# A change to a kernel

A Trainium2 kernel in Tile. Each change is traced through the code before it is run; then its result is given, and at the end why.

## The inputs

From the reference program:

~~~python
D_MODEL = 1024
BATCH = 1
SEQ = 256
DEPTH = 2
N_HEADS = 16
HEAD_DIM = D_MODEL // N_HEADS
CONV_WIDTH = 31
D_FF = ((8 * D_MODEL // 3) + 127) // 128 * 128
N_EXPERTS = 8
TOP_K = 2
Q_BLOCK = 128
EPS = 1e-6
N_A_LAYERS = (DEPTH + 1) // 2
N_B_LAYERS = DEPTH - N_A_LAYERS
N_DENSE = (DEPTH + 1) // 2
N_MOE = DEPTH // 2
FORGET_BIAS_MEAN = 2.0
N_MIXERS = 2
N_POOL_LAYERS = (DEPTH + 1) // 2
N_ATTN_LAYERS = DEPTH // 2
POOL_WINDOWS = (2, 4, 8, 16)
N_POOL_GROUPS = len(POOL_WINDOWS)
POOL_GC = D_MODEL // N_POOL_GROUPS
HEAD_DIM_2 = 64
N_HEADS_2 = D_MODEL // HEAD_DIM_2
N_KV_HEADS = 4
N_GROUPS = N_HEADS_2 // N_KV_HEADS
WINDOW = 128
BLOCK = 128
QKV_DIM = (N_HEADS_2 + 2 * N_KV_HEADS) * HEAD_DIM_2
D_FF_2 = 2816
CONV_W = 3
RMS_EPS = 1e-6
_drawn_inputs = setup_inputs
def setup_inputs(seed=0):
    out = dict(first_inputs(seed))
    for name, value in second_inputs(seed + 1).items():
        if name != "x":
            out[name + "_2"] = value
    return out
def setup_inputs(seed=0):
    import zlib
    import numpy as np
    out = dict(_drawn_inputs(seed))
    spreads = {}
    factors = {'pool_b_2': 2.817, 'attn_b_qkv_2': 4.136, 'ffn_conv_b_2': 3.291}
    for name, (base, spread) in spreads.items():
        noise = np.random.default_rng([zlib.crc32(name.encode()), seed]).standard_normal(out[name].shape)
        drawn = base * np.exp(spread * noise) if base else spread * noise
        out[name] = jnp.asarray(drawn.astype(out[name].dtype))
    for name, factor in factors.items():
        out[name] = (out[name] * factor).astype(out[name].dtype)
    return out
~~~

## The kernel

This version passes the check below. Parts that the changes do not touch are left out, as marked.

~~~python
import numpy as np
import concourse.bass as bass
import concourse.tile as tile
from concourse import mybir
F32 = mybir.dt.float32
F32R = mybir.dt.float32r
I32 = mybir.dt.int32
AF = mybir.ActivationFunctionType
ALU = mybir.AluOpType
AX = mybir.AxisListType
PSUM = bass.MemoryType.PSUM
P = 128
S = 256
# ... lines 14 to 21 left out
TAPS = 31
HEAD_SCALE = 0.125
# ... lines 24 to 27 left out
HIGH_BUFS = 4
LOW_BUFS = 3
VECS = ["gm0", "gf0", "gkv", "gm1", "gf1", "gfin", "hm0", "hf0", "hm1", "hf1", "hfin"]
# ... lines 31 to 33 left out
CONST_B = [("pb", 8), ("psc", 8), ("bq", 8), ("bk", 2), ("sink", 16),
# ... lines 35 to 52 left out
def unit_plan():
    u = []
    for p in range(4):
        u.append(("conv", "colm", "conv_w_in", 1024 + 256 * p))
        u.append(("conv", "colm", "conv_w_in", 256 * p))
    for p in range(4):
        u.append(("conv", "row", "conv_w_out", 256 * p))
    def ffn(ph, gate, up, g0, u0, down):
        for p in range(NP_FF):
            u.append((ph, "col", gate, g0 + 256 * p))
            u.append((ph, "col", up, u0 + 256 * p))
            if p > 1:
                u.append((ph, "row", down, 256 * (p - 2)))
        for p in (NP_FF - 2, NP_FF - 1):
            u.append((ph, "row", down, 256 * p))
    ffn("ffn", "gate", "up", 0, 0, "down")
    for p in range(4):
        u.append(("att", "col", "w_kvf", 256 * p))
    for what in ATT1:
        if what[0] == "q":
            u.append(("att", "col", "w_q", 256 * int(what[1])))
        elif what[0] == "v":
            u.append(("att", "half", "w_kvf", (4 * int(what[2]), 1024 + 512 * int(what[1]))))
        elif what[0] == "o" and what[-1] != "+":
            u.append(("att", "row", "w_o", 256 * int(what[1])))
    for e in range(NE):
        for c in range(5):
            for w in ("mgate", "mup"):
                for k0 in (0, 4):
                    u.append(("moe", "half", (w, e), (k0, 512 * c)))
            for r in range(2):
                u.append(("moe", "row", ("mdown", e), 512 * c + 256 * r))
        for k0 in (0, 4):
            u.append(("moe", "both", e, (k0, 2560)))
        u.append(("moe", "row", ("mdown", e), 2560))
    u.append(("pool", "pool", "pool", 0))
    ffn("ffa", "in0", "in0", FF, 0, "out0")
    u.append(("at2", "col", "qkv", 1024))
    for what in ATT2:
        if what[0] == "q":
            u.append(("at2", "colq", "qkv", int(what[1])))
        elif what[0] == "v":
            u.append(("at2", "col", "qkv", 1280))
        elif what[0] == "o" and what[-1] != "+":
            u.append(("at2", "rowq", "o2", int(what[1])))
    ffn("ffb", "in1", "in1", FF, 0, "out1")
    return u
PLAN = unit_plan()
def moe_unit(e, c, part):
    return e * EXP_UNITS + 6 * c + part
def moe_order():
    seq = [(e, c) for e in range(NE) for c in range(6)]
    out = []
    for i, (e, c) in enumerate(seq):
# ... lines 107 to 113 left out
BAND = -1
def consumption(phases):
    order = []
    base = {}
    for i, (ph, *_r) in enumerate(PLAN):
        base.setdefault(ph, i)
    for ph in ("conv", "ffn", "att", "moe", "pool", "ffa", "at2", "ffb"):
        if ph not in phases:
            continue
        idx = [i for i, r in enumerate(PLAN) if r[0] == ph]
        if ph == "moe":
            order += [base["moe"] + k for k in moe_order()]
        elif ph == "pool":
            order += [BAND] + idx
        else:
            order += idx
    return order, base
def pack_weights(I):
# ... lines 132 to 143 left out
    ws = np.empty((len(PLAN), P, 2048), np.float32)
    cols = np.concatenate([np.arange(64 * h, 64 * h + 64) for h in QPERM])
    for i, (_ph, kind, name, a) in enumerate(PLAN):
# ... lines 147 to 151 left out
        if kind == "both":
            k0, n0 = a
            for j, w in enumerate((src["mgate", name], src["mup", name])):
# ... lines 155 to 198 left out
def pack_consts(I):
# ... lines 200 to 207 left out
    c.update({
        "gm0": vec(I["mix_norm"][0]), "gf0": vec(I["ffn_norm"][0]), "gkv": vec(I["kv_norm"]),
        "gm1": vec(I["mix_norm"][1]), "gf1": vec(I["ffn_norm"][1]), "gfin": vec(I["final_norm"]),
# ... lines 211 to 216 left out
        "pb": vec(I["pool_b_2"][0]), "psc": vec(I["pool_scale_2"][0]),
# ... lines 218 to 227 left out
    a = np.concatenate([c[n] for n, _ in CONST_A], axis=1)
    b = np.concatenate([c[n] for n, _ in CONST_B], axis=1)
    late = np.concatenate([c[n] for n, _ in CONST_C] + [c["hrow"]], axis=1)
    return np.ascontiguousarray(a), np.ascontiguousarray(b), np.ascontiguousarray(late)
def pack(I):
    I = {k: np.asarray(v) for k, v in I.items()}
    ca, cb, cc = pack_consts(I)
    x = np.ascontiguousarray(I["x"][0].reshape(S, NT, P).transpose(2, 1, 0))
    return {"xt": x, "band": band_constants(), "ca": ca, "cb": cb, "cc": cc, "ws": pack_weights(I)}
class Stream:
    def __init__(self, nc, pools, ws, band, order, native):
        self.nc, self.ws, self.band, self.order, self.native = nc, ws, band, order, native
        self.rawp, self.hp, self.lp = pools
# ... lines 241 to 246 stand in the diff
            return
        t = room
        if t is None:
            t = self.rawp.tile([P, 2048], F32, name="raw")
        else:
            self.beyond.add(i)
        if self.order[i] < 0:
            self.nc.sync.dma_start(out=t[:, 0:BANDS[4]], in_=self.band)
        else:
            self.nc.sync.dma_start(out=t, in_=self.ws[self.order[i]])
        self.raw[i] = t
        self.nload += 1
    def load_halves(self, between):
        for i in range(2):
            self.raw[i] = self.rawp.tile([P, 2048], F32, name="raw")
        for m in range(2):
            for i in range(2):
                w = slice(1024 * m, 1024 * m + 1024)
                self.nc.sync.dma_start(out=self.raw[i][:, w], in_=self.ws[self.order[i], :, w])
# ... lines 266 to 268 left out
    def fill(self):
        while self.nload < len(self.order):
# ... lines 271 to 273 left out
                self.load(self.spare.pop(0))
            else:
                break
    def lend(self, tiles):
        self.spare, self.lent = list(tiles), True
        self.fill()
# ... lines 280 to 301 stand in the diff
            self.nl += 1
        self.fill()
    def cur(self, ahead=0):
        i = self.pos + ahead
        return (self.raw[i], None) if i in self.native else (self.hi[i], self.lo[i])
    def adv(self):
        i = self.pos
        if i in self.native:
            self.raw.pop(i)
        else:
            self.hi.pop(i)
            self.lo.pop(i)
        self.pos += 1
# ... lines 315 to 324 left out
class Builder:
    def __init__(self, tc, A, phases, ctx):
# ... lines 327 to 331 left out
        self.hp = ep(tc.tile_pool(name="hp", bufs=HIGH_BUFS))
        self.lp = ep(tc.tile_pool(name="lp", bufs=LOW_BUFS))
        self.b8 = ep(tc.tile_pool(name="b8", bufs=6))
        self.wk = ep(tc.tile_pool(name="wk", bufs=2))
        self.sm = ep(tc.tile_pool(name="sm", bufs=3))
# ... lines 337 to 340 left out
        self.ca = self.cp.tile([P, NA], F32, name="ca")
        self.cb = self.cp.tile([P, NB], F32, name="cb")
        nv = 8 * len(VECS)
        nc.sync.dma_start(out=self.ca[:, 0:nv], in_=A["ca"][:, 0:nv])
        for b in range(2):
            nc.sync.dma_start(out=self.x[:, 4 * b:4 * b + 4, :], in_=A["xt"][:, 4 * b:4 * b + 4, :])
# ... lines 347 to 352 stand in the diff
        self.ident = self.c("ident")
        self.one = self.c("one")
        self.identr = self.cp.tile([P, P], F32R, name="identr")
        self.cmaskr = self.cp.tile([P, P], F32R, name="cmaskr")
        self.dummy = self.cp.tile([P, 1], F32, name="dummy")
        nc.gpsimd.memset(self.dummy, 0.0)
# ... lines 359 to 361 left out
    def c(self, name, i=0, n=None):
        if name in OFF_A:
            t, (o, w) = self.ca, OFF_A[name]
        elif name in OFF_C:
            t, (o, w) = self.cc, OFF_C[name]
        else:
            t, (o, w) = self.cb, OFF_B[name]
        if n is None:
            return t[:, o:o + w]
        return t[:, o + i:o + i + n]
    def big(self, dt, name):
        return self.b8.tile([P, 2048], dt, name=name, tag="b8")
# ... lines 374 to 381 left out
    def unit_B(self, tag, xs):
        H, L = self.st.cur()
        ps = self.bank(tag)
        for m in range(2):
            o = ps[:, m * S:(m + 1) * S]
            for k in range(NT):
                w = slice(k * 256 + m * P, k * 256 + m * P + P)
                a = slice(k * S, (k + 1) * S)
                if L is None:
# ... lines 391 to 394 left out
    def acc_new(self):
        return [self.bank("acc") for _ in range(4)]
    def unit_down(self, acc, acts, first, last, tiles=range(NT)):
        units = [self.st.cur(i) for i in range(len(acts))]
        for j in tiles:
            o = acc[j // 2][:, (j % 2) * S:(j % 2 + 1) * S]
            for i, (xh, xl) in enumerate(acts):
                H, L = units[i]
                for m in range(2):
                    w = slice(m * 1024 + j * P, m * 1024 + j * P + P)
                    a = slice(m * S, (m + 1) * S)
                    self.mm3(o, H[:, w], L[:, w], xh[:, a], xl[:, a],
                             first and i == 0 and m == 0 and j % 2 == 0, last and i == len(acts) - 1 and m == 1)
    def unit_down_rows(self, acc, acts, last, ts=range(2)):
        units = [self.st.cur(i) for i in range(len(acts))]
        for t in ts:
            for q in range(2):
                for i, (xh, xl) in enumerate(acts):
                    H, L = units[i]
                    for m in range(2):
                        a = slice(m * S + t * P, m * S + t * P + P)
                        w = slice(m * 1024 + q * 512, m * 1024 + q * 512 + 512)
                        self.mm3(acc[2 * t + q], xh[:, a], xl[:, a], H[:, w], L[:, w], False,
# ... lines 418 to 423 left out
    def parts(self):
        t = self.wk.tile([P, 1024], F32R, name="parts", tag="y4", bufs=3)
        return t[:, 0:512], t[:, 512:1024]
    def split(self, src, h, l):
        self.nc.scalar.activation(out=h, in_=src, func=AF.Copy)
        self.nc.vector.tensor_tensor(out=l, in0=src, in1=h.bitcast(F32), op=ALU.subtract)
    def rows(self, t, b):
        return t[:, b * 512:(b + 1) * 512]
    def x2(self, b):
        return self.x[:, 2 * b:2 * b + 2, :].rearrange("p a s -> p (a s)")
# ... lines 434 to 444 left out
    def plus(self, t, u):
        self.nc.vector.tensor_tensor(out=t, in0=t, in1=u, op=ALU.add)
        return t
    def fold(self, t):
        return self.plus(t[:, 0:S], t[:, S:2 * S])
    def rstd(self, ss):
        v = self.sm.tile([P, 2], F32, name="v")
        self.nc.vector.tensor_scalar(v, ss, 1.0 / D, EPS, op0=ALU.mult, op1=ALU.add)
# ... lines 453 to 455 left out
    def rsqrt(self, v, n=2):
# ... lines 457 to 460 left out
        nc.vector.tensor_scalar(y.bitcast(I32), yi, -1, 0x5F3759DF, op0=ALU.mult, op1=ALU.add)
        for _ in range(3):
# ... lines 463 to 471 left out
    def newton(self, v, y, n):
# ... lines 473 to 478 left out
        nc.vector.scalar_tensor_tensor(y2, b, 1.5, y, op0=ALU.add, op1=ALU.mult)
# ... lines 480 to 482 left out
    def bcast_mm(self, r, tag):
        ps = self.bank(tag)
        for t in range(2):
            self.mm(ps[:, t * P:(t + 1) * P], r[:, t:t + 1].to_broadcast([P, P]), self.ident, True, True)
        return ps
    def bcast_out(self, ps, name="rb"):
        rb = self.wk.tile([P, S], F32, name=name, tag="rb")
        self.nc.scalar.activation(out=rb, in_=ps[:, :S], func=AF.Copy)
        return rb
    def rb2(self, rb):
        return rb[:, None, :].to_broadcast([P, 2, S])
    def v2(self, t):
        return t.rearrange("p (a s) -> p a s", a=2)
    def square(self, b):
        sq = self.wk.tile([P, 512], F32, name="sq", tag="w1", bufs=4)
        self.nc.scalar.activation(out=sq, in_=self.x2(b), func=AF.Square)
        return sq
    def gained_h(self, b, gain, xs):
        for j in (2 * b, 2 * b + 1):
            self.nc.scalar.activation(out=xs[0][:, j * S:(j + 1) * S], in_=self.x[:, j, :], func=AF.Copy,
                                      scale=self.c(gain, j, 1))
    def gained_l(self, b, gain, xs):
        for j in (2 * b, 2 * b + 1):
            w = slice(j * S, (j + 1) * S)
            self.nc.vector.scalar_tensor_tensor(xs[1][:, w], self.x[:, j, :], self.c(gain, j, 1),
                                                xs[0][:, w].bitcast(F32), op0=ALU.mult, op1=ALU.subtract)
    def added(self, acc, bias=None):
        def upd(b):
            if bias is None:
                self.nc.vector.tensor_tensor(out=self.x2(b), in0=self.x2(b), in1=acc[b], op=ALU.add)
                return
            for j in (2 * b, 2 * b + 1):
                self.nc.vector.scalar_tensor_tensor(
                    self.x[:, j, :], acc[b][:, (j % 2) * S:(j % 2 + 1) * S],
                    self.c(bias, j, 1), self.x[:, j, :], op0=ALU.add, op1=ALU.add)
        return upd
    def residual(self, upd, gain):
        xs = (self.big(F32R, "xh"), self.big(F32R, "xl")) if gain else None
        sqs = []
        for b in range(4):
            if upd is not None:
                upd(b)
# ... lines 525 to 528 left out
            if b > 1:
                self.plus(sqs[0], sqs[b - 1])
            sqs.append(self.square(b))
        if xs:
            self.gained_l(3, gain, xs)
        total = self.fold(self.plus(sqs[0], sqs[3]))
# ... lines 535 to 538 left out
    def conv(self):
        nc, st = self.nc, self.st
        W = TAPS - 1 + S
        xg = self.big(F32, "xg")
        self.table(AF.Sigmoid)
        sqs = []
        for b in range(4):
            sqs.append(self.square(b))
# ... lines 547 to 549 left out
            if b:
                self.plus(sqs[0], sqs[b])
        total = self.fold(sqs[0])
        xr = self.big(F32, "xr")
        cc = self.big(F32, "cc")
        def emit(fs, n=99):
            while fs and n:
# ... lines 557 to 563 left out
        def diag(p, k0):
            dg = self.big(F32, "dg")
            n = min(8, PE_TAPS[p] - k0)
            def one(k):
                for m in range(2):
                    i = m * n + k
                    nc.scalar.activation(out=dg[:, i * P:(i + 1) * P], in_=self.ident, func=AF.Copy,
                                         scale=self.c("cwdw", (2 * p + m) * TAPS + k0 + k, 1))
# ... lines 572 to 585 left out
        def glu(p, gps, aps, up, m):
            w = slice(m * S, (m + 1) * S)
# ... lines 588 to 594 left out
            nc.scalar.activation(out=t, in_=g, func=AF.Sigmoid, bias=self.c("cbin", 8 + 2 * p + m, 1))
            nc.vector.scalar_tensor_tensor(up[:, m * W + TAPS - 1:(m + 1) * W], a, self.c("cbin", 2 * p + m, 1), t,
                                           op0=ALU.add, op1=ALU.mult)
        def tap_act(p, up, i):
            k = PE_TAPS[p] + i
            d = self.rows(cc, p) if i == 0 else self.wk.tile([P, 512], F32, name="pr", tag=("sg", "us")[i % 2])
            for m in range(2):
                w = self.c("cwdw", (2 * p + m) * TAPS + k, 1)
                o, u = d[:, m * S:(m + 1) * S], up[:, m * W + k:m * W + k + S]
                if i == 0:
                    nc.scalar.activation(out=o, in_=u, func=AF.Identity, scale=w, bias=self.c("cbdw", 2 * p + m, 1))
                else:
                    nc.scalar.activation(out=o, in_=u, func=AF.Copy, scale=w)
            if i:
                nc.gpsimd.tensor_tensor(out=self.rows(cc, p), in0=self.rows(cc, p), in1=d, op=ALU.add)
            if i > 2 or p:
                emit(diags, 1)
        def tap(p, up, m, k):
# ... lines 613 to 617 left out
            else:
                nc.vector.scalar_tensor_tensor(o, u, w, o, op0=ALU.mult, op1=ALU.add)
        def taps_add(p, *banks):
            for ps in banks:
                nc.vector.tensor_tensor(out=self.rows(cc, p), in0=self.rows(cc, p), in1=ps, op=ALU.add)
        def padded():
            up = self.wk.tile([P, 2 * W], F32, name="up", tag="w1", bufs=4)
# ... lines 625 to 633 left out
        def centre(b):
            nc.vector.tensor_tensor(out=self.v2(self.rows(cc, b)), in0=self.v2(self.rows(cc, b)),
                                    in1=self.rb2(mub), op=ALU.subtract)
        def squares(b):
            sq[b] = self.wk.tile([P, 512], F32, name="csq", tag="y4", bufs=3)
            nc.scalar.activation(out=sq[b], in_=self.rows(cc, b), func=AF.Square)
# ... lines 640 to 651 left out
        for p in range(4):
            gps, aps = self.bank("g"), self.bank("g")
            ups.append(padded())
            accs.append([self.bank("acc") for _ in range(2)])
            up = ups[p]
            if p == 0:
# ... lines 658 to 664 left out
                for b in range(4):
                    nc.vector.tensor_tensor(out=self.v2(self.rows(xr, b)), in0=self.v2(self.rows(xg, b)),
                                            in1=self.rb2(rb), op=ALU.mult)
# ... lines 668 to 714 left out
        for b in range(3):
            emit(left[1], 1)
            centre(b)
            squares(b)
# ... lines 719 to 722 left out
        for b in (1, 2):
            nc.gpsimd.tensor_tensor(out=sq[0], in0=sq[0], in1=sq[b], op=ALU.add)
        taps_add(3, lps)
        squares(3)
# ... lines 727 to 729 left out
        for col, t in ((0, self.rows(cc, 3)), (4, sq[3])):
            half = self.wk.tile([P, S], F32, name="half", tag="rb")
            nc.vector.tensor_tensor(out=half, in0=t[:, 0:S], in1=t[:, S:2 * S], op=ALU.add)
# ... lines 733 to 739 left out
        nc.vector.tensor_scalar(v, ss[:, 4:8:2], 1.0 / D, EPS, op0=ALU.mult, op1=ALU.add)
        d2 = self.sm.tile([P, 2], F32, name="dmu2")
        nc.vector.scalar_tensor_tensor(d2, d, -1.0, d, op0=ALU.mult, op1=ALU.mult)
        nc.vector.tensor_tensor(out=v, in0=v, in1=d2, op=ALU.add)
# ... lines 744 to 748 left out
        sh, sl = self.big(F32R, "sh"), self.big(F32R, "sl")
        def low(b):
            nc.vector.tensor_tensor(out=self.rows(sl, b), in0=self.rows(cc, b),
                                    in1=self.rows(sh, b).bitcast(F32), op=ALU.subtract)
        for b in range(4):
            w = self.v2(self.rows(cc, b))
            nc.vector.tensor_tensor(out=w, in0=w, in1=self.rb2(rb[:, 0:S]), op=ALU.mult)
            nc.vector.tensor_tensor(out=w, in0=w, in1=self.rb2(drb[:, 0:S]), op=ALU.subtract)
            for j in (2 * b, 2 * b + 1):
                o = cc[:, j * S:(j + 1) * S]
                nc.scalar.activation(out=o, in_=o, func=AF.Silu, scale=self.c("lng", j, 1),
                                     bias=self.c("lnb", j, 1))
# ... lines 761 to 777 left out
    def ffn(self, xs, total, conv=None, rows=None):
        nc, st = self.nc, self.st
# ... lines 780 to 787 left out
        def convolved(ps, tile0, name):
# ... lines 789 to 794 left out
            for m in range(2):
                nc.scalar.activation(out=o[:, m * S:(m + 1) * S], in_=up[:, m * W:m * W + S], func=AF.Identity,
                                     scale=self.c(f"fw{conv}", 3 * (tile0 + m), 1),
                                     bias=self.c(f"fb{conv}", tile0 + m, 1))
# ... lines 799 to 905 left out
    def gates_rows(self, dram, pair):
        t = self.wk.tile([P, 512], F32, name="ck", tag=("us", "sg")[pair % 2])
        src = dram[2 * pair:2 * pair + 2, :].rearrange("h s -> (h s)")[None, :].to_broadcast([P, 512])
        self.nc.gpsimd.dma_start(out=t, in_=src)
        return t
    def att_scores(self, q, qo, kt, ko, g, bias, top, low, sinks=None):
        nc = self.nc
        w = (slice(0, P), slice(P, 384))
        ss, tops, dens = [], {}, {}
        def score(i):
            half = slice(64 * (i % 2), 64 * (i % 2) + 64)
# ... lines 917 to 920 left out
            ss.append(bias(4 * g + i, ps))
        def maxima(i):
            m = tops[i] = self.sm.tile([P, 2], F32, name="mx", bufs=4)
            for t in range(2):
                yield lambda t=t: nc.vector.tensor_reduce(out=m[:, t:t + 1], in_=ss[i][:, w[t]], op=ALU.max, axis=AX.X,
                                                          negate=sinks is None)
            def last():
                nm = m if sinks is None else top(4 * g + i, m)
                dens[i] = self.softmax_exp(ss[i], nm, None if sinks is None else sinks[:, 4 * g + i:4 * g + i + 1])
            yield last
        def quotients(i):
            d, es = dens[i]
            if es is not None:
                yield lambda: nc.vector.tensor_tensor(out=d, in0=d, in1=es, op=ALU.add)
# ... lines 935 to 940 left out
        for i in range(6):
# ... lines 942 to 947 left out
            while a or b:
# ... lines 949 to 953 left out
    def softmax_exp(self, s, nm, sink):
        nc = self.nc
        d = self.sm.tile([P, 2], F32, name="den", bufs=4)
        for t in range(2):
            w = slice(0, P) if t == 0 else slice(P, 384)
            nc.scalar.activation(out=s[:, w], in_=s[:, w], func=AF.Exp, bias=nm[:, t:t + 1],
                                 accum_out=d[:, t:t + 1])
        es = None
        if sink is not None:
            es = self.sm.tile([P, 2], F32, name="es", bufs=4)
            nc.scalar.activation(out=es, in_=nm, func=AF.Exp, bias=sink)
        return d, es
    def att_transpose(self, s, pt, tag):
# ... lines 967 to 971 left out
        nc.scalar.activation(out=pt, in_=ps[:, 0:384], func=AF.Copy)
    def att_values(self, pts, v, vo):
        ps = self.bank("g")
        for i in range(4):
            half = slice(64 * (i % 2), 64 * (i % 2) + 64)
# ... lines 977 to 982 left out
    def att1(self, upd):
        nc, st = self.nc, self.st
# ... lines 985 to 987 left out
        nc.scalar.activation(out=self.identr, in_=self.ident, func=AF.Copy)
        nc.scalar.activation(out=self.cmaskr, in_=self.c("cmask"), func=AF.Copy)
        kv, total = self.residual(upd, "gkv")
        kt = self.big(F32, "kt")
        v = self.big(F32, "v")
        v3 = v.rearrange("p (t n) -> p t n", t=2)
        mx = (self.big(F32R, "mxh"), self.big(F32R, "mxl"))
        pss = []
        for p in range(4):
            pss.append(self.unit_B("g", kv))
# ... lines 998 to 1020 left out
        def v_unit(c, half):
            if half == 0:
                vps[c] = [self.bank("acc") for _ in range(2)]
# ... lines 1024 to 1026 left out
            if half == 1:
                for t in range(2):
                    nc.scalar.activation(out=v3[:, t, 512 * c:512 * c + 512], in_=vps[c][t], func=AF.Copy,
                                         scale=r[:, t:t + 1])
        def q_unit(g, tag):
# ... lines 1032 to 1034 left out
            nc.vector.scalar_tensor_tensor(self.v2(q), self.v2(ps), HEAD_SCALE, self.rb2(rb),
                                           op0=ALU.mult, op1=ALU.mult)
            return q
        def bias(h, ps):
            for c0 in (0, S):
                self.mm(ps[:, c0:c0 + P], self.identr, self.cmaskr, False, True)
            s = self.wk.tile([P, 384], F32, name="s", tag="w1", bufs=4)
            c = ck[h // 2]
            o = (h % 2) * S
            for t in range(2):
                w = slice(0, P) if t == 0 else slice(P, 384)
                nc.vector.scalar_tensor_tensor(s[:, w], ps[:, w], cq[:, 16 * t + h:16 * t + h + 1],
                                               c[:, o:o + P + t * P], op0=ALU.add, op1=ALU.subtract)
            return s
        def scores(g, q, low):
            out = self.att_scores(q, lambda i: (i // 2) * S, kt, lambda i: (2 * g + i // 2) * S, g, bias, None, low)
# ... lines 1051 to 1055 left out
    def att_core(self, order, q_unit, v_unit, scores, values):
        st = self.st
        q, ss, pts, os, acc = {}, {}, {}, {}, None
        for what in order:
# ... lines 1060 to 1064 left out
            elif what[0] == "q":
                q[g] = q_unit(g, "acc" if acc is None else "g")
# ... lines 1067 to 1073 left out
            elif what[0] == "t":
                pts[g] = []
                for i in range(4):
                    if i % 2 == 0:
                        pair = self.wk.tile([P, 768], F32, name="pt", tag="y4", bufs=3)
                    pt = pair[:, 384 * (i % 2):384 * (i % 2) + 384]
                    self.att_transpose(ss[g][i], pt, "acc" if acc is None else "g")
                    pts[g].append(pt)
# ... lines 1082 to 1084 left out
            else:
                if acc is None:
# ... lines 1087 to 1093 left out
    def ahead(self):
        if not self.loaded:
            self.st.lend([self.big(F32, "ahead") for _ in range(2)])
        self.loaded = True
    def router(self, upd, gather_start):
        nc = self.nc
        self.ahead()
        hh, hl = self.big(F32R, "hh"), self.big(F32R, "hl")
        rw = self.sm.tile([P, 64], F32, name="rwg", bufs=1)
        nc.vector.tensor_tensor(out=rw.rearrange("p (j e) -> p j e", j=8),
                                in0=self.c("rw").rearrange("p (j e) -> p j e", j=8),
                                in1=self.c("gf1")[:, :, None].to_broadcast([P, 8, 8]), op=ALU.mult)
# ... lines 1106 to 1109 left out
        for b in range(4):
            q = b // 2
            if upd is not None:
                upd(b)
# ... lines 1114 to 1122 left out
            for t in range(2):
                sq = self.wk.tile([P, 512], F32, name="sq", tag="w1", bufs=4)
# ... lines 1125 to 1133 left out
        nc.vector.tensor_scalar(v, ss[:, 0:2], 1.0 / D, EPS, op0=ALU.mult, op1=ALU.add)
        nc.vector.scalar_tensor_tensor(v, ss[:, 2:4], 1.0 / D, v, op0=ALU.mult, op1=ALU.add)
        r = self.rsqrt(v)
        lg = self.sm.tile([P, 16], F32, name="lg", bufs=1)
        for t in range(2):
            nc.vector.scalar_tensor_tensor(lg[:, 8 * t:8 * t + 8], lps[:, 8 * t:8 * t + 8], r[:, t:t + 1],
                                           self.c("rb"), op0=ALU.mult, op1=ALU.add)
        def rows(q, t):
            return slice(1024 * t + 512 * q, 1024 * t + 512 * q + 512)
        for q in range(2):
            for t in range(2):
                nc.scalar.activation(out=hh[:, rows(q, t)], in_=hps[t, q], func=AF.Copy, scale=r[:, t:t + 1])
        def low(q):
            for t in range(2):
                w = rows(q, t)
                nc.vector.scalar_tensor_tensor(hl[:, w], hps[t, q], r[:, t:t + 1], hh[:, w].bitcast(F32),
                                               op0=ALU.mult, op1=ALU.subtract)
# ... lines 1151 to 1157 left out
        others, own = l3[:, :, None, :].to_broadcast([P, 2, 8, 8]), l3[:, :, :, None].to_broadcast([P, 2, 8, 8])
        nc.vector.tensor_tensor(out=m8(c1), in0=others, in1=own, op=ALU.is_equal)
        nc.vector.tensor_tensor(out=m8(c2), in0=others, in1=own, op=ALU.is_gt)
        nc.vector.tensor_tensor(out=c1, in0=c1, in1=self.c("lt8"), op=ALU.mult)
        nc.vector.tensor_tensor(out=c1, in0=c1, in1=c2, op=ALU.add)
        nc.vector.tensor_reduce(out=rank.rearrange("p (t a) -> p t a", t=2), in_=m8(c1), op=ALU.add, axis=AX.X)
# ... lines 1164 to 1175 left out
        pos = self.sm.tile([P, 16], F32, name="pos", bufs=1)
        nc.vector.tensor_copy(out=pos, in_=pps[:, 0:16])
        gather_start(0, sel, pos)
# ... lines 1179 to 1183 left out
        def gates():
            for t in range(2):
# ... lines 1186 to 1189 left out
                nc.scalar.activation(out=ex, in_=l, func=AF.Exp, bias=nm)
# ... lines 1191 to 1196 left out
        return hh, hl, sel, gate, pos, gates
    def moe(self, upd):
        nc, st = self.nc, self.st
        iota = self.c("iota")
        xg = {}
        def gather_start(p, sel, pos):
            m = self.wk.tile([P, 512], F32R, name="selm", tag="us")
            for t in range(2):
                for i in range(2):
                    e = 8 * t + 2 * p + i
                    nc.vector.tensor_scalar(m[:, t * S + i * P:t * S + i * P + P], iota, pos[:, e:e + 1],
                                            sel[:, e:e + 1], op0=ALU.is_equal, op1=ALU.mult)
            xg[p] = (self.big(F32R, "xgh"), self.big(F32R, "xgl"), m)
# ... lines 1210 to 1217 left out
        def gather_out(p, b, ps):
            h, l, _m = xg[p]
            for jj in range(2):
                j = 2 * b + jj
                w, o, g = slice(j * S, (j + 1) * S), ps[:, jj * S:(jj + 1) * S], self.c("gf1", j, 1)
                nc.scalar.activation(out=h[:, w], in_=o, func=AF.Copy, scale=g)
                nc.vector.scalar_tensor_tensor(l[:, w], o, g, h[:, w].bitcast(F32), op0=ALU.mult, op1=ALU.subtract)
# ... lines 1225 to 1228 left out
        def gates_pos(e):
            sg = self.wk.tile([P, S], F32, name="sgt", tag="w1", bufs=4)
            for t in range(2):
                c = 8 * t + e
                nc.vector.tensor_scalar(sg[:, t * P:(t + 1) * P], iota, pos[:, c:c + 1], gate[:, c:c + 1],
                                        op0=ALU.is_equal, op1=ALU.mult)
            return sg
        def gates_T(sg):
# ... lines 1237 to 1241 left out
            nc.scalar.activation(out=sg, in_=ps[:, :S], func=AF.Copy, accum_out=g)
            nc.vector.tensor_scalar(o, ps[:, :S], 0.0, None, op0=ALU.is_gt)
            return o, g
        def outputs(yps, g):
            h = self.wk.tile([P, 1024], F32R, name="yh", tag="y4", bufs=3)
            ls = []
            for q in range(2):
                w = slice(512 * q, 512 * q + 512)
                l = self.wk.tile([P, 512], F32R, name="yl", tag="w1", bufs=4)
                nc.scalar.activation(out=h[:, w], in_=yps[q], func=AF.Copy, scale=g)
                nc.vector.scalar_tensor_tensor(l, yps[q], g, h[:, w].bitcast(F32), op0=ALU.mult, op1=ALU.subtract)
                ls.append(l)
# ... lines 1254 to 1263 left out
        def scatter(y, selT):
            for b in range(4):
                self.plus(self.x2(b), scatter_mm(y, selT, b))
        def unit_rows(ps, xh, xl, e):
            for u in range(2):
                H, L = st.cur()
                for k in range(4):
                    kk = u * 4 + k
                    a = slice(kk * S + (e % 2) * P, kk * S + (e % 2) * P + P)
                    w = slice(k * 512, (k + 1) * 512)
                    self.mm3(ps, xh[:, a], xl[:, a], H[:, w], L[:, w], kk == 0, kk == NT - 1)
# ... lines 1275 to 1278 left out
        hh, hl, sel, gate, pos, gates = self.router(upd, gather_start)
        for q in range(2):
            ps = [self.bank("acc") for _ in range(2)]
# ... lines 1282 to 1292 left out
        def down(ah, al, e, c, ahead=True):
            nonlocal yps
            if c == 0:
                yps = [self.bank("acc") for _ in range(2)]
            nm = 4 if c < 5 else 2
            for u in range(nm // 2):
                H, L = st.cur()
                for mm in range(2):
                    m = 2 * u + mm
                    a = slice(m * P, (m + 1) * P)
                    first = c == 0 and m == 0
                    last = c == 5 and m == nm - 1
                    for q in range(2):
                        w = slice(mm * 1024 + q * 512, mm * 1024 + q * 512 + 512)
                        self.mm3(yps[q], ah[:, a], al[:, a], H[:, w], L[:, w], first, last)
                if ahead:
# ... lines 1309 to 1314 stand in the diff
            ps = self.bank("acc")
            for m in range(n // P):
                nc.tensor.transpose(ps[:, m * P:(m + 1) * P], a[:, m * P:(m + 1) * P], self.ident)
            h, l = self.parts()
            self.split(ps[:, :n], h[:, :n], l[:, :n])
            return h, l
        sgT = {}
        for i, (e, c) in enumerate(seq):
            n = 512 if c < 5 else 256
            xh, xl, _m = xg[e // 2]
            gps = self.bank("g")
            unit_rows(gps, xh, xl, e)
            g = self.wk.tile([P, 512], F32, name="gs")
            nc.scalar.activation(out=g[:, :n], in_=gps[:, :n], func=AF.Silu)
            if act is not None:
                ah, al = transposed(*act)
            st.h()
            while todo:
# ... lines 1333 to 1340 left out
            if e + 1 < NE:
                if e % 2 == 1:
                    if c == 0:
                        gather_start(e // 2 + 1, sel, pos)
                    if 1 <= c <= 4:
                        gather_step(e // 2 + 1, c - 1)
            if c < 5:
                ups = self.bank("g")
                unit_rows(ups, xh, xl, e)
# ... lines 1350 to 1356 left out
            if act is not None:
                down(ah, al, *seq[i - 1], ahead=i < len(seq) - 1)
            else:
                gates()
                self.pool_begin()
                self.pos2 = self.sm.tile([P, 16], F32, name="pos2", bufs=1)
                nc.vector.tensor_scalar(self.pos2, pos, -float(P), None, op0=ALU.add)
                self.most = nc.values_load(self.cnt[0:1, 8:9], min_val=0, max_val=S)
# ... lines 1365 to 1372 stand in the diff
    def last_scatter(self, mm):
        pss = {}
        def begin(b):
            pss[b] = mm(b)
        def upd(b):
            if b not in pss:
                begin(b)
            self.plus(self.x2(b), pss[b])
        upd.begin = begin
        return upd
    def overflow(self, hh, hl, sel, gate, pos):
        nc, tc, ws = self.nc, self.tc, self.A["ws"]
        iota = self.c("iota")
# ... lines 1386 to 1391 stand in the diff
            for t in range(2):
                pc = pos2[:, bass.ds(e + 8 * t, 1)]
                nc.vector.tensor_scalar(m[:, t * P:(t + 1) * P], iota, pc, sel[:, bass.ds(e + 8 * t, 1)],
                                        op0=ALU.is_equal, op1=ALU.mult)
                nc.vector.tensor_scalar(sg[:, t * P:(t + 1) * P], iota, pc, gate[:, bass.ds(e + 8 * t, 1)],
                                        op0=ALU.is_equal, op1=ALU.mult)
            xg = self.wk.tile([P, 1024], F32, name="xg2", tag="y4", bufs=3)
# ... lines 1399 to 1410 left out
                    nc.vector.tensor_scalar(xg[:, j * P:(j + 1) * P], ps[:, i * P:(i + 1) * P],
                                            self.c("gf1", j, 1), None, op0=ALU.mult)
            ps = self.bank("acc")
            for t in range(2):
                nc.tensor.transpose(ps[:, t * P:(t + 1) * P], sg[:, t * P:(t + 1) * P], self.ident)
            sgT = self.wk.tile([P, S], F32, name="sgT", tag="rb")
# ... lines 1417 to 1423 stand in the diff
            for c in range(6):
                n = 512 if c < 5 else 256
                res = []
                for which in range(2 if c < 5 else 1):
                    ps = self.bank("g")
                    for u in range(2):
# ... lines 1430 to 1434 left out
                    res.append(ps)
# ... lines 1436 to 1451 left out
            y = self.wk.tile([P, 1024], F32, name="y", tag="y4", bufs=3)
            for q in range(2):
                nc.vector.tensor_copy(out=y[:, 512 * q:512 * q + 512], in_=yps[q])
            for b in range(4):
# ... lines 1456 to 1459 left out
                nc.vector.tensor_tensor(out=self.x2(b), in0=self.x2(b), in1=ps, op=ALU.add)
        with tc.If(self.most > P):
# ... lines 1462 to 1465 left out
    def pool_begin(self):
        nc = self.nc
        self.gg = self.sm.tile([P, 8], F32, name="gg", bufs=1)
        self.og = self.sm.tile([P, 16], F32, name="og", bufs=1)
        self.pbs = self.sm.tile([P, 8], F32, name="pbs", bufs=1)
        nc.vector.tensor_tensor(out=self.gg, in0=self.c("gfin"), in1=self.c("hm0"), op=ALU.mult)
        nc.vector.tensor_tensor(out=self.pbs, in0=self.c("pb"), in1=self.c("psc"), op=ALU.mult)
        og = self.og.rearrange("p (j c) -> p j c", c=2)
        nc.vector.tensor_copy(out=og[:, :, 0], in_=self.one[:, 0:8])
        nc.vector.tensor_tensor(out=og[:, :, 1], in0=self.c("gfin"), in1=self.c("gfin"), op=ALU.mult)
    def pool(self, upd0):
        nc, st = self.nc, self.st
        if not hasattr(self, "gg"):
# ... lines 1479 to 1481 left out
        xh, xl = self.big(F32R, "xh"), self.big(F32R, "xl")
        ss = self.bank("acc")
        zps, sqs = [], []
        def squares(b):
            for m in range(2):
                j = 2 * b + m
                for t in range(2):
                    self.mm(ss[:, 2 * t:2 * t + 2], sqs[b][:, m * S + t * P:m * S + t * P + P],
                            self.og[:, 2 * j:2 * j + 2], j + t == 0, j == NT - 1)
        def mixed(b):
            ps = self.bank("g")
            for t in range(2):
                for k in range(2):
                    a = slice((2 * b + k) * S + t * P, (2 * b + k) * S + t * P + P)
# ... lines 1496 to 1539 stand in the diff
            ps = self.bank("acc")
            c, n = BANDS[b], P + (2 << b)
            for m in range(2):
                f = 2 * b * S + m * P
                self.mm(ps[:, m * S:m * S + n], z[:, f:f + P], band[:, c:c + n], m == 0, False)
                self.mm(ps[:, m * S + P:(m + 1) * S], z[:, f + S:f + S + P], band[:, c + n:c + n + P], False, True)
# ... lines 1546 to 1569 stand in the diff
        nc, st = self.nc, self.st
        self.cc = self.big(F32, "cc")
        nc.sync.dma_start(out=self.cc[:, 0:NC], in_=self.A["cc"][:, 0:NC])
        xs, total = self.residual(upd, "hm1")
        kt = self.big(F32, "kt")
        v = self.big(F32, "v")
# ... lines 1576 to 1583 left out
        def bcast():
            rb.append(self.bcast(r))
            self.scaled_rows(ps, kt[:, 0:512], rb[0])
            for m in range(2):
                o = kt[:, m * S:(m + 1) * S]
                nc.scalar.activation(out=o, in_=o, func=AF.Identity, bias=self.c("bk", m, 1))
        def v_unit():
# ... lines 1591 to 1594 left out
            for t in range(2):
                nc.vector.scalar_tensor_tensor(v3[:, t, :], ps[:, t * S:(t + 1) * S], r[:, t:t + 1], self.c("bv"),
                                               op0=ALU.mult, op1=ALU.add)
        def q_unit(u, tag):
# ... lines 1599 to 1604 left out
            for m in range(2):
                o = q[:, m * S:(m + 1) * S]
                nc.scalar.activation(out=o, in_=o, func=AF.Identity, bias=bq8[:, 2 * u + m:2 * u + m + 1],
                                     scale=HEAD_SCALE)
# ... lines 1609 to 1611 left out
        def bias(i, ps):
            h = QPERM[i]
            slope = 2.0 ** (-8.0 / 16 * (h + 1))
            s = self.wk.tile([P, 384], F32, name="s", tag="w1", bufs=4)
            nc.vector.scalar_tensor_tensor(s, dist, -slope, ps[:, 0:384], op0=ALU.mult, op1=ALU.add)
# ... lines 1617 to 1621 left out
        return self.att_core(ATT2, q_unit, v_unit, lambda g, q, low: self.att_scores(
            q, lambda i: (i // 2) * S, kt, lambda i: (g // 2) * S, g, bias, top, low, sinks),
            lambda g: (v3, lambda i: (2 * (g // 2) + i % 2) * 64))
    def final_begin(self):
        self.hrow = self.big(F32, "hrow")
        self.nc.gpsimd.dma_start(out=self.hrow[:, 0:D], in_=self.A["cc"][:, NC:NC + D])
    def final(self, t, acc):
# ... lines 1629 to 1632 left out
        for q in range(2):
            sq = self.wk.tile([P, 512], F32, name="sq", tag="w1", bufs=4)
            nc.scalar.activation(out=sq, in_=acc[q], func=AF.Square, accum_out=ss[:, q:q + 1])
        v = self.sm.tile([P, 2], F32, name="v")
        nc.vector.tensor_scalar(v, ss[:, 0:1].to_broadcast([P, 2]), 1.0 / D, EPS, op0=ALU.mult, op1=ALU.add)
        nc.vector.scalar_tensor_tensor(v, ss[:, 1:2].to_broadcast([P, 2]), 1.0 / D, v, op0=ALU.mult, op1=ALU.add)
# ... lines 1639 to 1644 left out
    def run(self):
        st, ph = self.st, self.phases
# ... lines 1647 to 1649 left out
        upd = None
        if "conv" in ph:
            upd = self.added(self.conv(), "cbo")
        if "ffn" in ph:
            upd = self.added(self.ffn(*self.residual(upd, "gf0")))
        if "att" in ph:
            upd = self.added(self.att1(upd))
        if "moe" in ph:
            upd = self.moe(upd)
        if "pool" in ph:
            upd = self.pool(upd)
        if "ffa" in ph:
            upd = self.added(self.ffn(*self.residual(upd, "hf0"), 0))
        if "at2" in ph:
            upd = self.added(self.att2(upd))
        if "ffb" in ph:
            parts = self.residual(upd, "hf1")
# ... lines 1667 to 1669 left out
        if upd is not None:
            for b in range(4):
                upd(b)
# ... lines 1673 to 1686 left out
~~~

## The check

Each version is built for the chip and then run in the instruction-level simulator with its race detector on. The run must end, and the outputs must be finite and agree with the reference within bounds. A version can fail by a data race, a semaphore race, a deadlock, NaN or inf, wrong values, a read of memory that it has not written, or a refusal by the build. The simulator fills memory that was never written with NaN and refuses most reads of bytes that still belong to an earlier tile. Tile gives a tile its slot at its first write; tiles of one tag take their slots in the order in which the code first writes them, while other ready work may be reordered; a deadlock over slots is found when the kernel is built.

## Change 1, to the kernel above

~~~diff
--- before.py
+++ after.py
@@ -241,6 +241,7 @@
         self.raw, self.hi, self.lo = {}, {}, {}
         self.nload = self.nh = self.nl = self.pos = 0
         self.beyond, self.spare, self.lent = set(), [], False
+        self.rooms, self.over = {}, 0
     def load(self, room=None):
         i = self.nload
         if i >= len(self.order):
@@ -280,22 +281,24 @@
     def back(self):
         self.spare, self.lent = [], False
     def h(self, most=9):
-        while most and self.nh < min(len(self.order), self.pos + HIGH_BUFS):
+        while most and self.nh < min(len(self.order), self.pos + HIGH_BUFS + self.over):
             i = self.nh
             if i not in self.native:
                 if i not in self.raw:
                     break
                 most -= 1
-                self.hi[i] = self.hp.tile([P, 2048], F32R, name="wh")
+                own = self.rooms.get(i)
+                self.hi[i] = own() if own else self.hp.tile([P, 2048], F32R, name="wh")
                 self.nc.scalar.activation(out=self.hi[i], in_=self.raw[i], func=AF.Copy)
             self.nh += 1
     def l(self, most=9):
-        while most and self.nl < min(self.nh, self.pos + LOW_BUFS):
+        while most and self.nl < min(self.nh, self.pos + LOW_BUFS + self.over):
             i = self.nl
             if i not in self.native:
                 most -= 1
                 raw = self.raw.pop(i)
-                t = self.lo[i] = self.lp.tile([P, 2048], F32R, name="wl")
+                own = self.rooms.get(i)
+                t = self.lo[i] = own() if own else self.lp.tile([P, 2048], F32R, name="wl")
                 self.nc.vector.tensor_tensor(out=t, in0=raw, in1=self.hi[i].bitcast(F32), op=ALU.subtract)
                 if self.lent and i in self.beyond:
                     self.spare.append(raw)
@@ -347,6 +350,9 @@
         order, self.base = consumption(phases)
         native = {i for i, o in enumerate(order) if o == BAND or PLAN[o][2] == "conv_w_in"}
         self.st = Stream(nc, (self.rawp, self.hp, self.lp), A["ws"], A["band"], order, native)
+        for i, o in enumerate(order):
+            if o != BAND and PLAN[o][1] == "pool":
+                self.st.rooms[i] = lambda: self.big(F32R, "pw")
         self.st.load_halves(lambda: nc.sync.dma_start(out=self.ca[:, nv:NA], in_=A["ca"][:, nv:NA]))
         self.st.fill()
         nc.sync.dma_start(out=self.cb, in_=A["cb"])
@@ -1309,6 +1315,10 @@
                     st.done()
                 else:
                     st.adv()
+                    if u == 0 and c < 5:
+                        st.over = 1
+                        st.h(1)
+                        st.l(1)
             if c == 5:
                 todo.append((outputs(yps, sgT[e][1]), sgT[e][0]))
         def transposed(a, n):
@@ -1365,8 +1375,8 @@
             act = (a, n)
         ah, al = transposed(*act)
         st.h(1)
+        st.l(1)
         down(ah, al, *seq[-1], ahead=False)
-        st.l(1)
         self.overflow(hh, hl, sel, gate, pos)
         y, w = todo.pop()
         return self.last_scatter(lambda b: scatter_mm(y, w, b))
@@ -1386,6 +1396,7 @@
         pos2 = self.pos2
         ci = self.cnt
         base = self.base["moe"]
+        ow, used = [self.big(F32, "ow") for _ in range(2)], []
         def expert(e):
             m = self.wk.tile([P, S], F32R, name="selm", tag="us")
             sg = self.wk.tile([P, S], F32, name="sgt", tag="w1", bufs=4)
@@ -1417,7 +1428,8 @@
             nc.vector.tensor_copy(out=sgT, in_=ps[:, :S])
             yps = [self.bank("acc") for _ in range(2)]
             def unit(c, part):
-                w = self.big(F32, "ow")
+                w = ow[len(used) % 2]
+                used.append(w)
                 src = ws[bass.ds(e * EXP_UNITS + (base + 6 * c + part), 1), :, :].rearrange("o p n -> (o p) n")
                 nc.sync.dma_start(out=w, in_=src)
                 return w
@@ -1496,44 +1508,46 @@
                     w = slice((2 * b + k) * 256, (2 * b + k) * 256 + 256)
                     self.mm3(ps[:, t * S:(t + 1) * S], xh[:, a], xl[:, a], H[:, w], L[:, w], k == 0, k == 1)
             zps.append(ps)
+        def lows(b):
+            for j in (2 * b, 2 * b + 1):
+                w = slice(j * S, (j + 1) * S)
+                nc.vector.scalar_tensor_tensor(xl[:, w], self.x[:, j, :], self.gg[:, j:j + 1],
+                                               xh[:, w].bitcast(F32), op0=ALU.mult, op1=ALU.subtract)
+        st.over = 2
+        if upd0 is not None:
+            for i in range(3):
+                upd0.begin(i)
+        for b in range(4):
+            if upd0 is not None:
+                upd0(b)
+            for j in (2 * b, 2 * b + 1):
+                nc.scalar.activation(out=xh[:, j * S:(j + 1) * S], in_=self.x[:, j, :], func=AF.Copy,
+                                     scale=self.gg[:, j:j + 1])
+            sqs.append(self.square(b))
+            if b:
+                lows(b - 1)
+            squares(b)
+            if b == 0 and upd0 is not None:
+                upd0.begin(3)
+            if b == 1:
+                mixed(0)
+        lows(3)
         st.h(1)
-        for b in range(5):
-            if b < 4:
-                if upd0 is not None:
-                    for i in ((0, 1, 2), (), (3,), ())[b]:
-                        upd0.begin(i)
-                    upd0(b)
-                sqs.append(self.square(b))
-                for j in (2 * b, 2 * b + 1):
-                    nc.scalar.activation(out=xh[:, j * S:(j + 1) * S], in_=self.x[:, j, :], func=AF.Copy,
-                                         scale=self.gg[:, j:j + 1])
-            if b == 3:
-                st.l(1)
-            if b:
-                for j in (2 * b - 2, 2 * b - 1):
-                    w = slice(j * S, (j + 1) * S)
-                    nc.vector.scalar_tensor_tensor(xl[:, w], self.x[:, j, :], self.gg[:, j:j + 1],
-                                                   xh[:, w].bitcast(F32), op0=ALU.mult, op1=ALU.subtract)
-                for j in (2 * b - 2, 2 * b - 1):
-                    nc.scalar.activation(out=self.x[:, j, :], in_=self.x[:, j, :], func=AF.Copy,
-                                         scale=self.c("gfin", j, 1))
-                squares(b - 1)
-                if b < 4:
-                    mixed(b - 1)
-        st.h(1)
+        st.l(1)
         v = self.sm.tile([P, 4], F32, name="vv")
         nc.vector.tensor_scalar(v[:, 0:2], ss[:, 0:4:2], 1.0 / D, EPS, op0=ALU.mult, op1=ALU.add)
         nc.vector.tensor_scalar(v[:, 2:4], ss[:, 1:4:2], 1.0 / D, None, op0=ALU.mult)
         nc.vector.scalar_tensor_tensor(v[:, 2:4], v[:, 0:2], EPS, v[:, 2:4], op0=ALU.mult, op1=ALU.add)
         r = self.rsqrt(v, 4)
-        mixed(3)
+        for b in (1, 2, 3):
+            mixed(b)
         z = self.big(F32, "z")
         outs = []
         rps = self.bcast_mm(r, "acc")
         for b in range(4):
             for t in range(2):
                 o, i = z[:, (2 * b + t) * S:(2 * b + t + 1) * S], zps[b][:, t * S:(t + 1) * S]
-                if b == 2:
+                if t:
                     nc.vector.tensor_scalar(o, i, r[:, 2 + t:3 + t], None, op0=ALU.mult)
                 else:
                     nc.scalar.activation(out=o, in_=i, func=AF.Copy, scale=r[:, 2 + t:3 + t])
@@ -1546,24 +1560,28 @@
             outs.append(ps)
             if b == 1:
                 rb1 = self.bcast_out(rps)
+        st.over = 0
         st.adv()
         st.adv()
-        def normed(b):
-            w = self.x[:, 2 * b:2 * b + 2, :]
-            engine = nc.vector if b < 2 else nc.gpsimd
-            engine.tensor_tensor(out=w, in0=w, in1=self.rb2(rb1), op=ALU.mult)
-            for j in (2 * b, 2 * b + 1):
-                w, p = self.x[:, j, :], self.pbs[:, j:j + 1]
-                if b < 2:
-                    nc.vector.tensor_scalar(w, w, p, None, op0=ALU.add)
-                else:
-                    nc.gpsimd.tensor_tensor(out=w, in0=w, in1=p.to_broadcast([P, S]), op=ALU.add)
-        def upd(b):
+        mix = {}
+        def mixer(b):
+            mix[b] = self.wk.tile([P, 512], F32, name="mix", tag="y4", bufs=3)
             for m in range(2):
                 j = 2 * b + m
-                nc.vector.scalar_tensor_tensor(self.x[:, j, :], outs[b][:, m * S:(m + 1) * S],
-                                               self.c("psc", j, 1), self.x[:, j, :], op0=ALU.mult, op1=ALU.add)
-        for b in range(4):
+                nc.scalar.activation(out=mix[b][:, m * S:(m + 1) * S], in_=outs[b][:, m * S:(m + 1) * S],
+                                     func=AF.Identity, scale=self.c("psc", j, 1), bias=self.pbs[:, j:j + 1])
+        def normed(b):
+            for j in (2 * b, 2 * b + 1):
+                nc.vector.scalar_tensor_tensor(self.x[:, j, :], self.x[:, j, :], self.c("gfin", j, 1), rb1,
+                                               op0=ALU.mult, op1=ALU.mult)
+        def upd(b):
+            if b < 3:
+                mixer(b + 1)
+            self.plus(self.x2(b), mix[b])
+            if b < 2:
+                normed(b + 2)
+        mixer(0)
+        for b in range(2):
             normed(b)
         return upd
     def att2(self, upd):
~~~

### Trace

1. The hunks, in order.
- `Stream.__init__`: adds `rooms` and `over`.
- `h`, `l`: both windows grow by `over`; a unit in `rooms` takes its F32R halves from its own allocator.
- `Builder.__init__`: the pool weight unit gets `self.big(F32R, "pw")`, tag b8, 6 slots.
- `down`: with `ahead` false, `u == 0`, `c < 5`: `over = 1`, `h(1)`, `l(1)`.
- End of `moe`: `st.l(1)` moves before the last `down`.
- `overflow`: two `ow` tiles (b8) made outside the `tc.If`, used alternately.
- `pool`, first part: new order of `begin`, `squares`, `lows`, `mixed`; the `gfin` scaling of x goes; `over = 2`.
- z evacuation: engine chosen by `t`, on g banks.
- `pool`, end: `mix` (tag y4), new `normed` and `upd`.

2. Stream counters. Call the two down units of (7,4) n and n+1, the down unit of (7,5) n+2, BAND n+3, pool n+4, ffa units F0 = n+5, F1 = n+6. `ahead` is false with `c < 5` only on the last trip. `done`, `fill` and the advance in `unit_rows` are left out; the windows bound nh ≤ n+4 and nl ≤ n+3 at pos = n.
- After `adv`, pos = n+1, over = 1. `h(1)` limit n+6: unit n+4 gets `pw` high, nh = n+5. `l(1)` limit min(n+5, n+5): BAND is skipped as native, n+4 gets `pw` low, nl = n+5.
- After the loop pos = n+2. `h(1)` limit n+7: F0 high in hp. `l(1)` limit min(n+6, n+6): F0 low in lp.
- Does `l` pop a raw that is missing? It stops at `self.nh`, and `h` breaks on `i not in self.raw`. It cannot.
- Is the low half of n+2 made before the last `down`? `l` walks in index order and has already passed n+2.

3. hp and lp slots. lp (3 slots) holds n, n+1, n+2 when F0 low is requested. It takes the slot of n, whose readers are the matmuls of `down` at u = 0, earlier in the code and independent of F0. No cycle forms. hp (4): n, n+1, n+2, F0 at most. In `pool`, pos = n+3, over = 2: `h(1)` limit n+9 gives F1 high, `l(1)` limit min(n+7, n+8) gives F1 low. hp and lp each hold F0 and F1, since the pool unit sits in b8. After `over = 0` and two `adv`, pos = n+5, and the windows reach n+9 and n+8: 4 and 3 tiles, equal to the slot counts.

4. b8 slots (6).
- At the `pw` writes: hh, hl, xgh and xgl of pair 3, pw, pw = 6. The two `ahead` tiles must already be gone, because gathering pair 3 beside pair 2 and hh, hl fills 6 in the unchanged code.
- At `overflow`: pair 3 was last read by `unit_rows` of the last trip; hh, hl, pw, pw, ow, ow = 6. Exactly full, nothing over.
- In `pool`: pw, pw, xh, xl, z = 5, once hh, hl and ow are released after the `If`.
- `residual` then takes two more; xh, xl and pw end at `mixed(3)`, which needs nothing later.

5. `ow`. `used` alternates at trace time: ow[0], ow[1], ow[0]. Each DMA writes the whole tile before its readers, and a rewrite carries a tracked write-after-read on the earlier matmuls. A fault would need three units fetched before the first is read; the loop is `for u in range(2)`, and the lines that call `unit` are left out. The tiles are declared outside the `If` and first written inside it; lines 1462 to 1465 are left out, and the Trainium skill does not say how such a slot is placed. The count in step 4 leaves room for both either way. No printed line reads `ow` outside the branch.

6. The new loop in `pool`.
- Before: `begin(0..2)`.
- b = 0: `upd0(0)`, xh rows 0,1, sq0, `squares(0)`, `begin(3)`.
- b = 1: `upd0(1)`, xh rows 2,3, sq1, `lows(0)`, `squares(1)`, `mixed(0)`. `mixed(0)` reads `(2*b+k)*S`, rows 0,1 of xh and xl, both written.
- b = 3: `lows(2)`, `squares(3)`; then `lows(3)`, so `mixed(1..3)` find rows 2 to 7 written.
- The tag of `scatter_mm` is left out. If acc (at least 4, by `acc_new`): pss0 is freed by `upd0(0)`, then ss, pss1, pss2, pss3 = 4. If g: three are held at most before `begin(3)`, and `mixed(0)` follows `upd0(1)`. Both fit.
- `ss`: start flag `j + t == 0` still falls on the first matmul, and j still rises 0 to 7. Other groups use other tiles, hence other banks.
- w1 (4): two `yl` plus sq0, then `begin(3)` frees `yl` earlier than before.

7. z evacuation. ScalarE reads columns 0:256 of `zps[b]` and VectorE columns 256:512 of the same bank, with no data dependence. Is this a bank conflict? The Trainium skill, "PSUM — Partial Sum Buffer", states that two engines in one bank and quadrant collide even read against read and on disjoint columns, so an order is required. Both reads are of the single tile `zps[b]`, and Tile serialises any pair of two engines on one bank within a tensor. That supplies the semaphore. Both branches scale by `r[:, 2 + t:3 + t]`.

8. Values. Old: x·gfin·rb1 + pbs + outs·psc. New: `normed` gives (x·gfin)·rb1; `mixer` gives outs·psc + pbs; `plus` adds them. Squares, xh and xl read x before any scaling in both versions. Order: `normed(0)`, `normed(1)`; `upd(0)` adds mix0 and norms block 2; `upd(1)` adds mix1 and norms block 3; `upd(2)`, `upd(3)` add. Each block is normed once, before its add.

9. Operands and slots of the tail. `mixer` is ScalarE from PSUM to SBUF, with [128,1] fp32 scale and bias as in the Identity of `tap_act`. `normed` has SBUF operands of [128,256], all from partition 0. `outs[b]` is written over m·256 to (m+1)·256 by the two matmuls and now has ScalarE as its only reader. `pbs` comes from `pool_begin`. `mix` holds at most 2 of 3 y4 slots before `plus` frees one. `rb1` (tag rb) lives to `upd(1)`; the printed part of `residual` takes no rb tile. No new tag appears, and `mix` and `pw` are no larger than the tiles already in y4 and b8, so space is unchanged.

10. Weighing. No printed line yields a certain fault. Possible ones, ranked: a build deadlock or refusal over `ow` first written inside the `If` with b8 exactly full, which rests on unseen lines; then a bank conflict at z. The riskiest new access is the split read of `zps[b]`, closed by both reads being slices of the one tile from `ps = self.bank("g")`. The version is expected to pass.

Verdict before the run: it passes the check (chance of passing: 68 in 100).

### Result

The version passed the check.

## Why change 1 passed

A near version deadlocked:

~~~text
DeadlockException: Deadlock detected!
Tile ow_10656 (needed by I-10571, BassTileConditionalBlock from kernel.py::1471) is waiting for a slot of tag 'b8' of pool 'b8' (bufs=6); only 4 of that tag's slots are held (by hh_4476, hl_4477, pw_10522, pw_10524), but this control-flow block can't start until as many are free as its body uses.
If the tiles on a line above must be live at the same time, raise bufs= for their tag or give some of them another tag.
  line 1699, in kernel: with _tile.TileContext(nc) as tc:
~~~

From that version to this one:

~~~diff
--- before.py
+++ after.py
@@ -1397,4 +1397,5 @@
         ci = self.cnt
         base = self.base["moe"]
+        ow, used = [self.big(F32, "ow") for _ in range(2)], []
         def expert(e):
             m = self.wk.tile([P, S], F32R, name="selm", tag="us")
@@ -1428,5 +1429,6 @@
             yps = [self.bank("acc") for _ in range(2)]
             def unit(c, part):
-                w = self.big(F32, "ow")
+                w = ow[len(used) % 2]
+                used.append(w)
                 src = ws[bass.ds(e * EXP_UNITS + (base + 6 * c + part), 1), :, :].rearrange("o p n -> (o p) n")
                 nc.sync.dma_start(out=w, in_=src)
@@ -1564,5 +1566,5 @@
         mix = {}
         def mixer(b):
-            mix[b] = self.wk.tile([P, 512], F32, name="mix", tag="w1", bufs=4)
+            mix[b] = self.wk.tile([P, 512], F32, name="mix", tag="y4", bufs=3)
             for m in range(2):
                 j = 2 * b + m
~~~

The tightest place is tag b8 (`bufs=6`) at `with tc.If(self.most > P):`. The change puts the pool unit's halves there through `self.big(F32R, "pw")`. They are written before the block and read by `mixed` after it, while `hh` and `hl` are passed into `overflow`. Four slots are held and two are free.

The deciding rule comes from the message: a "control-flow block can't start until as many are free as its body uses".

The near version called `self.big(F32, "ow")` in every `unit`, so its body needed more than two slots. The message lists the holders hh_4476, hl_4477, pw_10522 and pw_10524, with ow_10656 waiting. The `pw` tiles are released only after the block, so the wait never ends.

The kernel before the change has the same per-unit line. There the pool unit came from `hp` and `lp`, which likely left four slots free.

This version makes exactly two tiles, `ow, used = [self.big(F32, "ow") for _ in range(2)], []`, and `ow[len(used) % 2]` alternates them: 4 + 2 = 6. The other line that differs, the tag of `mix`, is not in b8 and does not change this count; whether `w1` would also have passed is not run. No message shows whether the branch was taken, so the alternation may be not run. The chip is not run.

The trace in hindsight. Step 4 decided it: "hh, hl, pw, pw, ow, ow = 6" names the four holders that the near version's message lists. The trace did not reach the block's start rule, so it never said why two fixed tiles are needed. Step 10 ranked this doubt first, yet called the `zps[b]` read the riskiest new access.

The pass settles step 5's doubt about tiles declared outside the `If`. Steps 2 and 3 assumed counter values set by the left-out `done`; the message confirms only that both `pw` tiles precede the block. Step 5 (callers of `unit`) and step 6 (tag of `scatter_mm`, source of `H, L`) rested on left-out lines.

To carry over. When a change makes more tiles of a tag live across a `tc.If`, count the slots held at the block's entry and the free ones against what the body uses from that tag (here 4 + 2 = 6). A body that allocates a tile on every trip can need more slots than one that uses fixed tiles in turn.
